# Rotation of the transposed-weight PSUM banks and a second key-major buffer for the last ten pieces of stick-breaking attention

A Trainium2 kernel in raw Bass, reviewed for correctness before it was run.

## The reference

~~~python
import jax, jax.numpy as jnp
from jax import lax
import numpy as np
D_MODEL = 1024
BATCH = 1
SEQ = 1024
DEPTH = 1
N_META = 16
BLOCK = 128
SB_HEADS = 8
SB_HEAD_DIM = 64
SB_WIDTH = SB_HEADS * SB_HEAD_DIM
HG_HEADS = 4
HG_EXPAND = 128
HG_HEAD_DIM = 128
HG_F_WIDTH = HG_HEADS * HG_EXPAND
HG_WIDTH = HG_HEADS * HG_HEAD_DIM
MIX_WIDTH = SB_WIDTH + HG_WIDTH
IN_WIDTH = 3 * SB_WIDTH + 2 * HG_F_WIDTH + 2 * HG_WIDTH
D_FF = -(-8 * D_MODEL // (3 * 256)) * 256
RMS_EPS = 1e-6
kernel_name = "hymba_stickbreak_hgrn2_hybrid"
def rmsnorm(x, g):
    xf = x.astype(jnp.float32)
    y = xf * lax.rsqrt(jnp.mean(xf * xf, axis=-1, keepdims=True) + RMS_EPS)
    return (y * g.astype(jnp.float32)).astype(x.dtype)
def group_rmsnorm(o, g, n_heads):
    B, L, W = o.shape
    of = o.astype(jnp.float32).reshape(B, L, n_heads, W // n_heads)
    of = of * lax.rsqrt(jnp.mean(of * of, axis=-1, keepdims=True) + RMS_EPS)
    return of.reshape(B, L, W) * g.astype(jnp.float32)
def split_heads(a, n_heads):
    B, L, W = a.shape
    return a.reshape(B, L, n_heads, W // n_heads).transpose(0, 2, 1, 3)
def merge_heads(a):
    B, H, L, d = a.shape
    return a.transpose(0, 2, 1, 3).reshape(B, L, H * d)
def stick_breaking_attention(q, k, v, key_valid):
    B, H, L, Dh = q.shape
    nb = L // BLOCK
    scale = Dh ** -0.5
    q_blocks = q.reshape(B, H, nb, BLOCK, Dh).transpose(2, 0, 1, 3, 4)
    key_pos = jnp.arange(L)
    def one_block(args):
        blk, qb = args
        q_pos = blk * BLOCK + jnp.arange(BLOCK)
        z = jnp.einsum('bhqd,bhkd->bhqk', qb, k).astype(jnp.float32) * scale
        visible = (key_pos[None, :] < q_pos[:, None]) & key_valid[None, :]
        log_beta = jax.nn.log_sigmoid(z)
        log_one_minus = jnp.where(visible, jax.nn.log_sigmoid(-z), 0.0)
        later = lax.cumsum(log_one_minus, axis=3, reverse=True) - log_one_minus
        w = jnp.where(visible, jnp.exp(log_beta + later), 0.0)
        return jnp.einsum('bhqk,bhkd->bhqd', w.astype(v.dtype), v)
    out = lax.map(one_block, (jnp.arange(nb), q_blocks))
    return out.transpose(1, 2, 0, 3, 4).reshape(B, H, L, Dh)
def hgrn2_chunkwise(q, k, v, log_f):
    B, H, L, Dk = q.shape
    Dv = v.shape[-1]
    nc = L // BLOCK
    def to_chunks(a):
        return a.astype(jnp.float32).reshape(B, H, nc, BLOCK, a.shape[-1]).transpose(2, 0, 1, 3, 4)
    causal = jnp.tril(jnp.ones((BLOCK, BLOCK), dtype=bool))
    def step(S, inp):
        qc, kc, vc, gc = inp
        b = jnp.cumsum(gc, axis=2)
        diff = b[:, :, :, None, :] - b[:, :, None, :, :]
        decay = jnp.exp(jnp.where(causal[:, :, None], diff, -jnp.inf))
        scores = jnp.einsum('bhtsk,bhsk->bhts', qc[:, :, :, None, :] * decay, kc)
        o = (jnp.einsum('bhts,bhsv->bhtv', scores, vc)
             + jnp.einsum('bhtk,bhkv->bhtv', qc * jnp.exp(b), S))
        b_last = b[:, :, -1:, :]
        S = (S * jnp.exp(b_last[:, :, 0, :, None])
             + jnp.einsum('bhsk,bhsv->bhkv', kc * jnp.exp(b_last - b), vc))
        return S, o
    S0 = jnp.zeros((B, H, Dk, Dv), jnp.float32)
    _, o = lax.scan(step, S0, (to_chunks(q), to_chunks(k), to_chunks(v), to_chunks(log_f)))
    return o.transpose(1, 2, 0, 3, 4).reshape(B, H, L, Dv)
def hybrid_layer(h, key_valid, lower_bound, norm1_g, w_in, sb_norm_g, hg_norm_g, w_out,
                 norm2_g, w_gate, w_up, w_down):
    dt = h.dtype
    u = rmsnorm(h, norm1_g)
    proj = u @ w_in
    cuts = np.cumsum([SB_WIDTH, SB_WIDTH, SB_WIDTH, HG_F_WIDTH, HG_F_WIDTH, HG_WIDTH])
    sb_q, sb_k, sb_v, hg_q, hg_f, hg_i, hg_g = jnp.split(proj, cuts, axis=-1)
    o_sb = stick_breaking_attention(split_heads(sb_q, SB_HEADS), split_heads(sb_k, SB_HEADS),
                                    split_heads(sb_v, SB_HEADS), key_valid)
    o_sb = group_rmsnorm(merge_heads(o_sb), sb_norm_g, SB_HEADS)
    lb = lower_bound.astype(jnp.float32)
    log_f = jnp.logaddexp(jnp.log(lb), jnp.log1p(-lb) + jax.nn.log_sigmoid(hg_f.astype(jnp.float32)))
    hg_k = -jnp.expm1(log_f)
    valid = key_valid[None, :, None]
    log_f = jnp.where(valid, log_f, 0.0)
    hg_k = jnp.where(valid, hg_k, 0.0)
    o_hg = hgrn2_chunkwise(split_heads(hg_q, HG_HEADS), split_heads(hg_k, HG_HEADS),
                           split_heads(hg_i, HG_HEADS), split_heads(log_f, HG_HEADS))
    o_hg = group_rmsnorm(merge_heads(o_hg), hg_norm_g, HG_HEADS) * jax.nn.silu(hg_g.astype(jnp.float32))
    mix = jnp.concatenate([o_sb, o_hg], axis=-1).astype(dt) @ w_out
    h = h + mix
    u2 = rmsnorm(h, norm2_g)
    ffn = (jax.nn.silu(u2 @ w_gate) * (u2 @ w_up)) @ w_down
    return h + ffn
def setup_inputs(seed: int = 0) -> dict:
    key = jax.random.key(seed)
    ks = jax.random.split(key, 16)
    f32 = jnp.float32
    nrm = lambda k, shape, s: jax.random.normal(k, shape, f32) * s
    return {
        "x": nrm(ks[0], (BATCH, SEQ, D_MODEL), 1.0),
        "meta_tokens": nrm(ks[1], (N_META, D_MODEL), 1.0),
        "norm1_g": 1.0 + nrm(ks[2], (DEPTH, D_MODEL), 0.02),
        "w_in": nrm(ks[3], (DEPTH, D_MODEL, IN_WIDTH), D_MODEL ** -0.5),
        "sb_norm_g": 1.0 + nrm(ks[4], (DEPTH, SB_WIDTH), 0.02),
        "hg_norm_g": 1.0 + nrm(ks[5], (DEPTH, HG_WIDTH), 0.02),
        "hg_lb_logits": nrm(ks[6], (DEPTH + 1, HG_F_WIDTH), 0.5),
        "w_out": nrm(ks[7], (DEPTH, MIX_WIDTH, D_MODEL), MIX_WIDTH ** -0.5),
        "norm2_g": 1.0 + nrm(ks[8], (DEPTH, D_MODEL), 0.02),
        "w_gate": nrm(ks[9], (DEPTH, D_MODEL, D_FF), D_MODEL ** -0.5),
        "w_up": nrm(ks[10], (DEPTH, D_MODEL, D_FF), D_MODEL ** -0.5),
        "w_down": nrm(ks[11], (DEPTH, D_FF, D_MODEL), D_FF ** -0.5),
        "final_norm_g": 1.0 + nrm(ks[12], (D_MODEL,), 0.02),
    }
def reference(x, meta_tokens, norm1_g, w_in, sb_norm_g, hg_norm_g, hg_lb_logits, w_out,
              norm2_g, w_gate, w_up, w_down, final_norm_g):
    B = x.shape[0]
    pad = jnp.zeros((B, BLOCK - N_META, D_MODEL), x.dtype)
    meta = jnp.broadcast_to(meta_tokens.astype(x.dtype)[None], (B, N_META, D_MODEL))
    h = jnp.concatenate([pad, meta, x], axis=1)
    L = h.shape[1]
    key_valid = jnp.arange(L) >= (BLOCK - N_META)
    lower_bounds = jnp.cumsum(jax.nn.softmax(hg_lb_logits.astype(jnp.float32), axis=0), axis=0)
    for layer in range(DEPTH):
        h = hybrid_layer(h, key_valid, lower_bounds[layer], norm1_g[layer], w_in[layer],
                         sb_norm_g[layer], hg_norm_g[layer], w_out[layer], norm2_g[layer],
                         w_gate[layer], w_up[layer], w_down[layer])
    h = rmsnorm(h, final_norm_g)
    return h[:, BLOCK:, :]
_drawn_inputs = setup_inputs
def setup_inputs(seed=0):
    import zlib
    import numpy as np
    out = dict(_drawn_inputs(seed))
    spreads = {}
    factors = {'sb_norm_g': 4.888, 'hg_norm_g': 7.726, 'norm2_g': 4.975, 'final_norm_g': 2.889}
    for name, (base, spread) in spreads.items():
        noise = np.random.default_rng([zlib.crc32(name.encode()), seed]).standard_normal(out[name].shape)
        drawn = base * np.exp(spread * noise) if base else spread * noise
        out[name] = __import__('jax').numpy.asarray(drawn.astype(out[name].dtype))
    for name, factor in factors.items():
        out[name] = (out[name] * factor).astype(out[name].dtype)
    return out
~~~

## The kernel before

This version passed the check below.

Parts that the change does not touch are left out, as marked.

~~~python
import concourse.bass as bass
from concourse import mybir
from contextlib import ExitStack
F32 = mybir.dt.float32
F32R = mybir.dt.float32r
BF16 = mybir.dt.bfloat16
I32 = mybir.dt.int32
ALU = mybir.AluOpType
ACT = mybir.ActivationFunctionType
P = 128
D = 1024
SEQ = 1024
META = 16
L = SEQ + META
KT = D // P
TT = SEQ // P
SB_HEADS, SB_DIM = 8, 64
HG_HEADS, HG_DIM = 4, 128
SB_WIDTH = SB_HEADS * SB_DIM
HG_WIDTH = HG_HEADS * HG_DIM
SBQ, SBK, SBV, HGQ, HGF, HGI, HGG = (512 * n for n in range(7))
D_FF = -(-8 * D // (3 * 256)) * 256
FG = D_FF // 256
EPS = 1e-6
SB_SCALE = SB_DIM ** -0.5
MASKED = -1e30
CW = 256
CHUNK = KT * CW
HALF = 512
UNIT = 4
LEVELS = [1, 2, 4, 8, 16, 32, 64]
# ... lines 32 to 38 left out
CUTS = {0: [0, 144], 1: [0, 272], 2: [0, 400], 3: [0, 272, 528], 4: [0, 272, 656], 5: [0, 400, 784],
        6: [0, 400, 912], 7: [0, 272, 656, 1040]}
PIECES = []
# ... lines 42 to 45 left out
OFFSETS = {1: L - 272, 2: 512}
# ... lines 47 to 55 left out
PER_PAIR = len(PIECES) // 4
# ... lines 57 to 61 left out
HALF_ENDS = [last_piece(TT * (e // 2) + 4 * (e % 2) + 3) for e in range(8)]
HEAD_USES = ["a0", "a1", "a2", "b0", "b1", "b2", "bt0", "bt1", "bm", "q0", "q1", "g0", "g1"]
PAIR_USES = HEAD_USES[:11]
NEXT_USES = ["a0", "a1", "a2", "q0", "b0", "b1", "b2", "bt0", "bt1", "bm", "q1"]
LATE_USES = ["a0", "a1", "a2", "q0", "b0", "b1", "b2", "bt0", "bm", "q1", "bt1"]
THIRDS = [slice(0, 352), slice(352, 704), slice(704, L)]
FIRST_USES = ["a0", "b0", "a1", "b1", "a2", "b2"] + HEAD_USES[6:]
USES = [(j, u) for j in range(8) for u in (FIRST_USES if j == 0 else HEAD_USES if j < 4 else
                                 PAIR_USES if j == 4 else NEXT_USES if j == 5 else LATE_USES)]
USE = {ju: n for n, ju in enumerate(USES)}
CHUNKS = []
# ... lines 73 to 79 left out
CHUNK_NO = {c[0]: n for n, c in enumerate(CHUNKS)}
CHUNK_NO["O", 2], CHUNK_NO["O", 3] = len(CHUNKS), len(CHUNKS) + 1
FIRST_FILL = {2: ["b0.0"], 3: ["b0.1"], 4: ["b1.0"], 6: ["b1.1"], 7: ["b2.0"], 8: ["b2.1"], 9: ["bt0"],
              10: ["bt1", "bm"], 12: ["q1.0"], 13: ["q1.1"]}
LATER_FILL = {2: ["a0.0"], 3: ["a0.1"], 4: ["a1.0"], 5: ["a1.1"], 6: ["a2.0"], 7: ["a2.1"], 8: ["q0.0"], 9: ["q0.1"],
              10: ["b0.0", "b0.1"], 11: ["b1.0", "b1.1"], 12: ["b2.0", "b2.1"], 13: ["bt0", "bm"],
              14: ["q1.0"], 15: ["q1.1"], 16: ["bt1"]}
FILL = {}
# ... lines 88 to 90 left out
SUMS_AT = {n + 4 - e % 2: e for e, n in enumerate(HALF_ENDS[:7])}
SPREAD_AT = {n + 2: e for n, e in SUMS_AT.items() if e < 5}
LAST_HALVES = [6, 5, 7]
CHUNKS_GU = 2 * FG
PRODUCTS = [("P1", 0), ("P2", 0), ("P1", 1), ("P2", 1), ("P5", 0), ("P5", 1), ("P6", 0), ("P3", 0), ("P7", 0),
# ... lines 96 to 100 left out
NO = {key: m for m, key in enumerate(PRODUCTS)}
LAST = {n: max(m for m, key in enumerate(PRODUCTS) if key[1] == n) for n in range(CHUNKS_GU)}
RING = 10
OUT_SEQ = [(t, c) for c in (0, 1) for t in range(4)] + [(4, 0), (4, 1)] + \
    [(t, c) for t in range(4) for c in (2, 3)] + [(4, 2), (4, 3)] + [(t, c) for t in (5, 6, 7) for c in range(4)]
OUT_NO = {g: n for n, g in enumerate(OUT_SEQ)}
ADDS = [(t, c // 2) for t, c in OUT_SEQ if c % 2]
ADD_NO = {a: n for n, a in enumerate(ADDS)}
ADD_BANK = dict(zip(ADDS, [0, 1, 2, 3, 4, 5, 6, 7, 5, 6, 7, 4, 5, 6, 7, 4]))
FF_TILES = D_FF // P
TAIL = 4
def hybrid_layer(nc, x, meta, norm1_g, w_in, sb_g, hg_g, lb_logits, w_out, norm2_g,
# ... lines 113 to 118 left out
    f_spill = nc.dram_tensor("f_spill", [D_FF, SEQ], F32).ap()
    h_spill = nc.dram_tensor("h_spill", [SEQ, D], F32).ap()
    ctx = ExitStack()
    with ctx:
        def sb(name, shape, dt=F32, stack=ctx):
            return stack.enter_context(nc.sbuf_tensor(name, shape, dt))
        def signal(name, credit=0):
            return Signal(ctx.enter_context(nc.semaphore(name)), credit)
# ... lines 127 to 152 left out
        U = UNIT * P
# ... lines 154 to 231 left out
        SETS = [(6, 7, 1), (5, 4, 0)]
        DOWN_BANKS = [2, 3, 6, 7, 1, 4, 5, 0]
# ... lines 234 to 239 left out
        ps = ctx.enter_context(nc.psum_tensor("ps", [P, 8 * HALF], F32))
        def bank(n, w=HALF, rows=P):
            return ps[0:rows, n * HALF:n * HALF + w]
        X_PARTS = [slice(0, HALF), slice(HALF, SEQ)]
        TOKEN_TILES = [slice(t * P, (t + 1) * P) for t in range(TT)]
        META_COLS = slice(SEQ, L)
        MIX_HG = SB_WIDTH // P
        KEY_HALVES = [slice(0, P // 2), slice(P // 2, P)]
        QUARTERS = [slice(32 * i, 32 * i + 32) for i in range(4)]
        UNITS = [(h, half) for h in range(HG_HEADS) for half in range(2)]
# ... lines 250 to 325 left out
        class Norm:
            def __init__(self, name, src, dst, square, a_hi, a_lo):
                self.a_hi, self.a_lo = a_hi, a_lo
                self.src, self.dst, self.square = src, dst, square
# ... lines 330 to 342 left out
            def high(self, act, t, s, rows=P):
                act.wait_ge(self.turned.sem, self.turned.done(t + 1))
                for b in range(2):
                    src = bank(2 * s + b).rearrange("p (k t) -> p k t", k=4)[:, :, 0:rows]
                    nc.scalar.activation(self.a_hi[:, 4 * b:4 * b + 4, self.cols(t, rows)], src, ACT.Copy)\
                        .then_inc(self.hi.sem, 1)
            def scale(self, dve, t, s, rows=P):
                dve.wait_ge(self.rooted.sem, self.rooted.done(t + 1))
                nc.vector.reciprocal(rstd[0:rows, s:s + 1], std[0:rows, s:s + 1]).then_inc(self.inverted.sem, 1)
                dve.wait_ge(self.inverted.sem, self.inverted.done(t + 1))
                dve.wait_ge(self.turned.sem, self.turned.free(t + 1))
                nc.vector.scalar_tensor_tensor(self.dst[0:rows, s], self.src(t, s, rows), rstd[0:rows, s:s + 1],
                                               gain[0:rows], ALU.mult, ALU.mult).then_inc(self.normed.sem, 1)
# ... lines 356 to 363 left out
            def transposes(self, pe, t, s, rows=P):
                pe.wait_ge(self.normed.sem, self.normed.done(t + 1))
                pe.wait_ge(self.lo.sem, self.lo.free(2 * t + 2))
                for k in range(KT):
                    last = nc.tensor.transpose(bank(2 * s + k // 4)[:, (k % 4) * P:(k % 4) * P + rows],
                                               self.dst[0:rows, s, k * P:(k + 1) * P], ident[0:rows, 0:rows])
                last.then_inc(self.turned.sem, 1)
        def rows_of(t):
            return P if t < TT else META
        n1 = Norm("n1", lambda t, s, rows: x_in[:, t, :] if t < TT else x_meta[:], x_norm, x_sq, act_hi, act_lo)
        def load_chunk(sp, name):
# ... lines 375 to 388 left out
            for d, src in parts:
                sp.dma_start(d, src).then_inc(w_came.sem, 16 if len(parts) == 2 else 32)
        CHUNK_HALVES = [slice(0, CHUNK // 2), slice(CHUNK // 2, CHUNK)]
        def copy_part(name, c):
# ... lines 393 to 414 left out
        def project(pe, j, u, piece=None):
# ... lines 416 to 421 left out
            if not piece:
                back = 2 if USES[n][0] < 5 else 1
                if n >= back:
                    pe.wait_ge(p_evac.sem, p_evac.done(n - back + 1))
                    if j == 5 and u == "a0":
                        pe.wait_ge(p_evac.sem, p_evac.done(n))
                if u in ("a0", "a1") and 0 < j < 5:
                    pe.wait_ge(g_silu.sem, g_silu.done(2 * j - 1 + part))
# ... lines 430 to 441 left out
            elif kind == "bt":
                pe.wait_ge(p_evac.sem, p_evac.done(USE[j, "b2"] + 1))
                for c in range(UNIT):
                    a = part * HALF + c * P
# ... lines 446 to 450 left out
        def evacuate(act, j, u):
# ... lines 452 to 472 left out
            else:
# ... lines 474 to 477 left out
                last = nc.scalar.activation(gate_buf[par][:, cols], bank(b), ACT.Sigmoid)
            last.then_inc(p_evac.sem, 1)
        def right(ap, h):
            return ap.rearrange("p (b two j) -> p b two j", two=2, j=h)[:, :, 1, :]
        def unit_scores(pe, n):
# ... lines 483 to 486 left out
            if n:
                pe.wait_ge(advanced.sem, advanced.done(4 * n))
                pe.wait_ge(o_evac.sem, o_evac.done(n))
                pe.wait_ge(h_root.sem, h_root.done(n))
            if half == 0 and head:
                pe.wait_ge(h_scaled.sem, h_scaled.done(2 * head))
            for c in range(UNIT):
                last = nc.tensor.transpose(bank(6)[:, c * P:(c + 1) * P], kd[128][:, c * P:(c + 1) * P], ident[:])
            last.then_inc(k_turned.sem, 1)
            for c in range(UNIT):
                cc = slice(half * HALF + c * P, half * HALF + (c + 1) * P)
                for rows in KEY_HALVES:
                    nc.tensor.matmul(bank(0)[rows, c * P:(c + 1) * P],
                                     bk[:, par, cc.start + rows.start:cc.start + rows.stop], bq[:, par, cc],
                                     start=True, stop=True)
            for l, h in enumerate(LEVELS):
                for c in range(UNIT):
                    keys = bk[:, par, half * HALF + c * P:half * HALF + (c + 1) * P] if h == 1 else \
                        kd[h][:, c * P:(c + 1) * P]
                    a = (l % 2) * 2 * P + c * (P // 2)
                    for rows in KEY_HALVES:
                        last = nc.tensor.matmul(bank(1 + l // 2)[rows, a:a + P // 2], keys[:, rows],
                                                right(qd[h][:, c * P:(c + 1) * P], h), start=True, stop=True)
# ... lines 510 to 590 left out
        def recurrence_scalar(act):
            def keys(n):
                act.wait_ge(k_turned.sem, k_turned.done(n + 1))
                if n:
                    act.wait_ge(h_sum.sem, h_sum.done(n))
                    if n % 2 == 0:
                        act.wait_ge(h_spread.sem, h_spread.done(n - 1))
                nc.scalar.activation(kd_nat[:], bank(6), ACT.Copy).then_inc(k_nat.sem, 1)
            def outputs(n):
                head, half = UNITS[n]
                act.wait_ge(o_done.sem, o_done.done(n + 1))
                act.wait_ge(grown.sem, grown.done(n + 1))
                nc.scalar.activation((kd_nat, scores)[n % 2][:], bank(0), ACT.Square).then_inc(h_square.sem, 1)
                nc.scalar.activation(mixed[:, MIX_HG + head, X_PARTS[half]], bank(0), ACT.Copy)\
                    .then_inc(o_evac.sem, 1)
            def roots(n):
# ... lines 607 to 611 left out
            for h in range(-1, HG_HEADS):
# ... lines 613 to 633 left out
                if j < HG_HEADS:
                    act.wait_ge(meta_turned.sem, meta_turned.done(j + 1))
                    nc.scalar.activation(meta_rows[:], bank(6, P, META), ACT.Copy).then_inc(meta_nat.sem, 1)
                    evacuate(act, j, "g0")
                else:
# ... lines 639 to 646 left out
        def tree_steps(dve, n):
            head, half = UNITS[n]
            cols = X_PARTS[half]
            q, f, k = bq[:, head % 2, cols], bf[:, head % 2, cols], bk[:, head % 2, cols]
            def stage(ins, m):
                ins.then_inc(tree.sem, 1)
# ... lines 653 to 670 left out
            for m, h in enumerate(LEVELS[1:]):
                if h == P // 2 and n:
                    dve.wait_ge(o_done.sem, o_done.done(n))
                b = U // (2 * h)
# ... lines 675 to 684 left out
        def recurrence_vector(dve):
            def place(n):
                head, half = UNITS[n]
                dve.wait_ge(scored.sem, scored.done(n + 1))
                if n:
                    dve.wait_ge(h_sum.sem, h_sum.done(n))
                if half == 0 and n:
                    dve.wait_ge(h_spread.sem, h_spread.done(n))
                nc.vector.tensor_tensor(scores[:].rearrange("p (c t) -> p c t", c=UNIT),
# ... lines 694 to 696 left out
                for b in range(4):
                    levels = min(2, len(LEVELS) - 2 * b)
                    v = "p (l c t) -> p l c t"
                    msk = level_mask[:, 2 * b:2 * b + levels, :].unsqueeze(2)\
# ... lines 701 to 705 left out
                for m, h in enumerate(LEVELS):
                    dst = right(scores[:], h)
                    src = masked[:, m * 2 * P:(m + 1) * 2 * P].rearrange("p (a j) -> p a j", j=h)
                    dve.wait_ge(placed.sem, placed.done(12 * n + 5 + m))
                    nc.vector.tensor_tensor(dst, dst, src, ALU.add).then_inc(placed.sem, 1)
                if half:
                    dve.wait_ge(o_done.sem, o_done.done(n))
# ... lines 713 to 743 left out
            def prepare(j):
                par = j % 2
                dve.wait_ge(p_evac.sem, p_evac.done(USE[j, "a2"] + 1))
                nc.vector.tensor_scalar(bf[:, par], bf[:, par], one_minus[:, j:j + 1], lower[:, j:j + 1],
                                        ALU.mult, ALU.add)
# ... lines 749 to 757 left out
                nc.vector.tensor_tensor(meta_decay[:, META:], bk[:, par, SEQ:L], meta_decay[:, 0:META],
                                        ALU.mult).then_inc(meta_k.sem, 1)
                dve.wait_ge(p_evac.sem, p_evac.done(USE[j, "q1"] + 1))
                tree_steps(dve, 2 * j)
            dve.wait_ge(fills.sem, 1)
            for h in range(-1, HG_HEADS):
# ... lines 764 to 776 left out
                    if j:
                        dve.wait_ge(o_done.sem, o_done.done(2 * j))
                    nc.vector.tensor_copy(state[:, 0], bank(6, P)).then_inc(started.sem, 1)
                if h >= 0:
                    invert(2 * h + 1)
                    widen(2 * h + 1)
                    finish(2 * h)
                for half in range(2):
                    if j < HG_HEADS:
                        n = USE[j, f"g{half}"]
                        g = gate_buf[j % 2][:, X_PARTS[half]]
                        dve.wait_ge(p_evac.sem, p_evac.done(n + 1))
                        nc.vector.tensor_tensor(g, g, bank(bank_of(n)), ALU.mult).then_inc(g_silu.sem, 1)
                if h >= 0:
                    if h == HG_HEADS - 1:
                        dve.wait_ge(g_silu.sem, g_silu.done(2 * HG_HEADS))
                    finish(2 * h + 1)
        NP = len(PIECES)
        SCALAR_COPIES = range(3 * PER_PAIR, NP - 2)
        def filling(n):
            for j, part in FILL.get(n, []):
                u, _, piece = part.partition(".")
                yield j, u, int(piece) if piece else None
        def tiles_of(n):
            return key_tiles(PIECES[n][2], PIECES[n][3])
        FILLED_BY = {n: USE[last[-1][0], last[-1][1].partition(".")[0]]
                     for n in SPREAD_AT for last in [[f for m in range(n) for f in FILL.get(m, [])]] if last}
        def turned(q, tiles=UNIT):
            return bank(4 + 2 * q, tiles * P).rearrange("p (i h q) -> p i h q", h=2, q=P // 2)
        def turned_to(q, tiles):
            return probs_t[:, :, 0:tiles * P].rearrange("p h (i q) -> p i h q", q=P)[:, :, :, KEY_HALVES[q]]
        def attention_tensor(pe):
            def score(n):
                pair, b, lo, hi, width, buf = PIECES[n]
                kv, w = pair % 2, hi - lo
                if b == 0:
                    pe.wait_ge(p_evac.sem, p_evac.done(USE[4 + pair, "q0" if pair else "q1"] + 1))
                if b == 4 and hi == width and pair:
                    pe.wait_ge(p_evac.sem, p_evac.done(USE[4 + pair, "q1"] + 1))
                if n >= 2:
                    pe.wait_ge(sig_done.sem, 2 * (n - 1))
                if n - 4 in SUMS_AT:
                    pe.wait_ge(s_root.sem, SUMS_AT[n - 4] + 1)
                if n - 2 in SUMS_AT:
                    head_norm_tensor(pe, SUMS_AT[n - 2], "sums", bank(n % 2)[:, HALF - 8:HALF])
                for q in QUARTERS:
                    for par in range(2):
                        rows = slice(64 * par, 64 * par + 64)
                        last = nc.tensor.matmul(bank(2 * par + n % 2, w)[q],
                                                bq[rows, kv, b * P + q.start:b * P + q.stop],
                                                bf[rows, kv, lo:hi], start=True, stop=hi < width)
                if hi == width:
                    for par in range(2):
                        last = nc.tensor.matmul(bank(2 * par + n % 2, w)[:, w - P:w], ident_bf[:], hidden_bf[:],
                                                start=False, stop=True)
                last.then_inc(z_done.sem, 1)
            def turn(n):
                buf, off = PIECES[n][5], OFFSETS.get(PIECES[n][1], 0)
                if n:
                    pe.wait_ge(pt_first.sem, n)
                    pe.wait_ge(pt_second.sem, n)
                for par in range(2):
                    pe.wait_ge(w_done.sem, 2 * n + par + 1)
                    for i, (col, _) in enumerate(tiles_of(n)):
                        last = [nc.tensor.transpose(turned(q)[:, i, par], probs[rows, par, buf, off + col:off + col + P],
                                                    ident[rows, rows]) for q, rows in enumerate(KEY_HALVES)]
                for ins in last:
                    ins.then_inc(t_done.sem, 1)
            def values(n):
                pair, b, lo, hi, width, _ = PIECES[n]
                tiles = tiles_of(n)
                pe.wait_ge(pt_first.sem, n + 1)
                pe.wait_ge(pt_second.sem, n + 1)
                e = 2 * pair + b // 4
                if hi == width and b % 4 == 0 and pair:
                    pe.wait_ge(p_evac.sem, p_evac.done(USE[4 + pair, "bt1" if b else "bm"] + 1))
                if hi == width and b % 4 == 0 and e:
                    pe.wait_ge(av_evac.sem, av_evac.done(e))
                for i, (_, t) in enumerate(tiles):
                    for par in range(2):
                        v = bv_meta[:, pair % 2, par * SB_DIM:(par + 1) * SB_DIM] if t == TT else \
                            bv[:, pair % 2, t * P + par * SB_DIM:t * P + (par + 1) * SB_DIM]
                        dst = ps[64 * par:64 * par + 64, 5 * HALF + (b % 4) * P:5 * HALF + (b % 4 + 1) * P]
                        last = nc.tensor.matmul(dst, v, probs_t[:, par, i * P:(i + 1) * P],
                                                start=hi == width and i == 0, stop=lo == 0 and i == len(tiles) - 1)
                if lo == 0 and b % 4 == 3:
                    last.then_inc(av_done.sem, 1)
            project(pe, HG_HEADS + 1, "q0")
            pe.wait_ge(h_mixed.sem, h_mixed.done(2 * HG_HEADS))
            score(0)
            score(1)
            for n in range(NP):
                if n + 2 < NP:
                    score(n + 2)
                if n in SPREAD_AT:
                    if n in FILLED_BY:
                        pe.wait_ge(p_evac.sem, p_evac.done(FILLED_BY[n] + 1))
                    head_norm_tensor(pe, SPREAD_AT[n], "spread", bank(7))
                if n:
                    values(n - 1)
                turn(n)
                for f in filling(n):
                    if n in SPREAD_AT:
                        pe.wait_ge(s_mixed.sem, SPREAD_AT[n] + 1)
                    project(pe, *f)
            values(NP - 1)
        def head_norm_tensor(pe, e, step, psum):
            if step == "sums":
                pe.wait_ge(s_square.sem, s_square.done(e + 1))
                for c in range(UNIT):
                    for rows in QUARTERS:
                        last = nc.tensor.matmul(psum[rows, 2 * c:2 * c + 2],
                                                squares[:, c * P + rows.start:c * P + rows.stop],
                                                ones_pair[:], start=True, stop=True)
                last.then_inc(s_sum.sem, 1)
            else:
                pe.wait_ge(s_wide.sem, s_wide.done(e + 1))
                for c in range(UNIT):
                    last = nc.tensor.transpose(psum[:, c * P:(c + 1) * P], spread[:, c * P:(c + 1) * P], ident[:])
                last.then_inc(s_spread.sem, 1)
        def kept_of(e):
            return kept[:, 8 * (e - 5):8 * (e - 5) + 8]
        WIDE = {5: spread, 6: squares, 7: probs_t[:, 0]}
        SPREAD_BANK = {5: 4, 6: 6, 7: 7}
        def last_norms_scalar(act):
            act.wait_ge(s_sum.sem, s_sum.done(8))
            nc.scalar.activation(kept_of(7), bank(7, 8), ACT.Sqrt, scale=1.0 / SB_DIM, bias=eps).then_inc(s_root.sem, 1)
            nc.scalar.activation(kept[:, 0:16], kept[:, 0:16], ACT.Sqrt, scale=1.0 / SB_DIM, bias=eps)\
# ... lines 905 to 927 left out
        def head_norm_scalar(act, e, psum):
            act.wait_ge(s_sum.sem, s_sum.done(e + 1))
            if e >= 5:
                nc.scalar.activation(kept_of(e), psum, ACT.Copy).then_inc(s_root.sem, 1)
                return
            if e:
# ... lines 934 to 951 left out
        SPLITS = [(4 + t, half) for t in range(4) for half in range(2)] + \
            [(0, 0), (0, 1), (1, 0), (1, 1), (2, 0), (3, 0), (2, 1), (3, 1)]
        SPLIT_AT = {3 * PER_PAIR + 3 + i: SPLITS[2 * i:min(2 * i + 2, 13)] for i in range(7)}
        def split_scalar(act, t, half):
            if t < 4:
                e = 2 * t + half
                act.wait_ge(s_mixed.sem, s_mixed.done(e + 1 if e < 5 else 6 + LAST_HALVES.index(e)))
            act.wait_ge(p_done.sem, p_done.done(len(USES)))
            nc.scalar.activation(tok_hi[:, t, X_PARTS[half]], mixed[:, t, X_PARTS[half]], ACT.Copy)\
                .then_inc(m_hi.sem, 1)
        def split_vector(dve, t, half):
# ... lines 963 to 965 left out
        CHUNK_AT = {10: ("A", 6), PER_PAIR: ("B", 6), PER_PAIR + 13: ("A", 7), 2 * PER_PAIR + 13: ("O", 0)}
        def attention_scalar(act):
            def sigmoids(n):
                pair, b, lo, hi, width, buf = PIECES[n]
                w, cols = hi - lo, place_of(n)
                act.wait_ge(z_done.sem, z_done.done(n + 1))
                if last_user(n) is not None:
                    act.wait_ge(t_done.sem, t_done.done(2 * last_user(n) + 2))
                for par in range(2):
                    nc.scalar.activation(beta[:, par, buf, cols], bank(2 * par + n % 2, w), ACT.Sigmoid,
                                         scale=-SB_SCALE).then_inc(beta_done.sem, 1)
                for par in range(2):
                    nc.scalar.activation(probs[:, par, buf, cols], bank(2 * par + n % 2, w), ACT.Sigmoid,
                                         scale=SB_SCALE).then_inc(sig_done.sem, 1)
            def out_evac(e):
                act.wait_ge(av_done.sem, av_done.done(e + 1))
                if e:
                    act.wait_ge(s_sum.sem, s_sum.done(e))
                nc.scalar.activation(squares, bank(5), ACT.Square).then_inc(s_square.sem, 1)
                nc.scalar.activation(mixed[:, e // 2, X_PARTS[e % 2]], bank(5), ACT.Copy).then_inc(av_evac.sem, 1)
            def evacuate_filled(n):
                for j, u, piece in filling(n):
                    if piece != 0:
                        evacuate(act, j, u)
            evacuate(act, HG_HEADS + 1, "q0")
            act.wait_ge(h_mixed.sem, h_mixed.done(2 * HG_HEADS))
            sigmoids(0)
            sigmoids(1)
            for n in range(NP):
                if n + 2 < NP:
                    sigmoids(n + 2)
                w = len(tiles_of(n))
                act.wait_ge(t_done.sem, t_done.done(2 * n + 2))
                nc.scalar.activation(turned_to(0, w), turned(0, w), ACT.Copy).then_inc(pt_first.sem, 1)
                if n in SCALAR_COPIES:
                    nc.scalar.activation(turned_to(1, w), turned(1, w), ACT.Copy).then_inc(pt_second.sem, 1)
                if n in SUMS_AT:
                    head_norm_scalar(act, SUMS_AT[n], bank(n % 2)[:, HALF - 8:HALF])
                evacuate_filled(n)
                if n - 1 in HALF_ENDS:
                    out_evac(HALF_ENDS.index(n - 1))
                for part in range(2):
                    if n - part in CHUNK_AT:
                        high_chunk(act, CHUNK_AT[n - part], None, part)
                for t, half in SPLIT_AT.get(n, []):
                    split_scalar(act, t, half)
            out_evac(7)
        def attention_vector(dve):
            def weigh(n):
                pair, b, lo, hi, width, buf = PIECES[n]
                a, z = place_of(n).start, place_of(n).stop
                for par in range(2):
                    c = beta[:, par, buf, a:z][:, ::-1]
                    dve.wait_ge(beta_done.sem, beta_done.done(2 * n + par + 1))
                    if hi == width:
                        begin = 1.0
                    else:
                        dve.wait_ge(scanned.sem, scanned.done(2 * (n - 1) + par + 1))
                        begin = beta[:, par, buf, z:z + 1]
                    nc.vector.tensor_tensor_scan(c, c, ones[:, 0:1].to_broadcast([P, hi - lo]),
                                                 begin, ALU.mult, ALU.mult).then_inc(scanned.sem, 1)
                end = z if hi < width else z - 1
                for par in range(2):
                    dve.wait_ge(scanned.sem, scanned.done(2 * n + par + 1))
                    dve.wait_ge(sig_done.sem, sig_done.done(2 * n + par + 1))
                    p_ = probs[:, par, buf, a:end]
                    nc.vector.tensor_tensor(p_, p_, beta[:, par, buf, a + 1:end + 1], ALU.mult)\
                        .then_inc(w_done.sem, 1)
            dve.wait_ge(h_mixed.sem, h_mixed.done(2 * HG_HEADS))
            weigh(0)
            weigh(1)
            for n in range(NP):
                w = len(tiles_of(n))
                if n in SPREAD_AT:
                    head_norm_finish(dve, SPREAD_AT[n], bank(7))
                if n not in SCALAR_COPIES:
                    dve.wait_ge(t_done.sem, t_done.done(2 * n + 2))
                    nc.vector.tensor_copy(turned_to(1, w), turned(1, w)).then_inc(pt_second.sem, 1)
                if SUMS_AT.get(n - 1, 5) < 5:
                    head_norm_widen(dve, SUMS_AT[n - 1])
                if n + 2 < NP:
                    weigh(n + 2)
                for part in range(2):
                    if n - 1 - part in CHUNK_AT:
                        low_chunk(dve, CHUNK_AT[n - 1 - part], part)
                for t, half in SPLIT_AT.get(n, []):
                    split_vector(dve, t, half)
        with nc.Block() as blk:
            @blk.sync
            def _(sp):
                for t in range(TT):
                    sp.dma_start(x_in[:, t], x2[t * P:(t + 1) * P, :]).then_inc(x_came[t].sem, 16)
                    if t == 3:
                        load_chunk(sp, ("A", 0))
                sp.dma_start(x_meta[:], meta).then_inc(x_came[TT].sem, 16)
                for name, _, _ in CHUNKS[1:]:
                    load_chunk(sp, name)
                load_chunk(sp, ("O", 2))
                load_chunk(sp, ("O", 3))
                def load_raw(n):
                    src = w_gate_v if n % 2 == 0 else w_up_v
                    sp.dma_start(raw[n % 2].rearrange("p (k n) -> p k n", k=KT),
                                 src[:, :, bass.ts(n // 2, CW)]).then_inc(raw_came[n % 2].sem, 16)
                def spill_h(t):
                    sp.wait_ge(o_add.sem, o_add.done(ADD_NO[t, 1] + 1))
# ... lines 1071 to 1107 left out
                load_down(1)
                sp.wait_ge(block_lo.sem, block_lo.done(len(PRODUCTS)))
                load_down(2)
                load_down(3)
# ... lines 1112 to 1125 left out
            def _(pool):
# ... lines 1127 to 1131 left out
                with nc.allow_non_contiguous_dma(reason="a gain for each partition"):
                    for dst, src in ((sbg, sb_g[0]), (hgg, hg_g[0]), (logit0, lb_logits[0]), (logit1, lb_logits[1])):
                        pool.dma_start(dst, src.rearrange("(t p) -> p t", p=P)).then_inc(consts.sem, 16)
                nc.gpsimd.memset(ones[:], 1.0)
                nc.gpsimd.memset(ones_pair[:], 1.0)
# ... lines 1137 to 1154 left out
                pool.wait_ge(n1.normed.sem, n1.normed.done(TT + 1))
                pool.wait_ge(n1.turned.sem, n1.turned.done(TT + 1))
                for h in LEVELS[1:]:
                    last = nc.gpsimd.memset(fac[h][:], 1.0)
# ... lines 1159 to 1165 left out
                pool.dma_start(gain[:], final_g.rearrange("(a n) -> a n", a=1).to_broadcast([P, D]))\
                    .then_inc(gain3.sem, 16)
                pool.wait_ge(product_done.sem, product_done.done(len(PRODUCTS)))
                for t in range(TT):
                    pool.wait_ge(x_came[t].sem, 32)
# ... lines 1171 to 1173 left out
            def _(act):
# ... lines 1175 to 1209 left out
                def block_high(m):
# ... lines 1211 to 1225 left out
                    else:
                        act.wait_ge(s4_done.sem, s4_done.done(n + 1))
                        src = raw_block(n, 1, 0)
                    nc.scalar.activation(ring(m)[0].rearrange("p (k n) -> p k n", k=UNIT), src, ACT.Copy)\
                        .then_inc(block_hi.sem, 1)
                def hold_p1(n):
                    act.wait_ge(product_done.sem, product_done.done(NO["P1", n] + 1))
                    if n >= 2:
                        act.wait_ge(weighed[0].sem, weighed[0].done(n - 1))
                    nc.scalar.activation(held[n % 2][0], bank(SETS[n % 2][0]), ACT.Copy).then_inc(p1_held.sem, 1)
                def hold_p5(n):
                    act.wait_ge(product_done.sem, product_done.done(NO["P5", n] + 1))
                    if n >= 2:
                        act.wait_ge(weighed[3].sem, weighed[3].done(n - 1))
                    nc.scalar.activation(held[n % 2][2], bank(SETS[n % 2][2]), ACT.Copy).then_inc(p5_held.sem, 1)
                def hold_u2(n):
                    act.wait_ge(product_done.sem, product_done.done(NO["P6", n] + 1))
                    if n >= 2:
                        act.wait_ge(weighed[1].sem, weighed[1].done(n - 1))
                    nc.scalar.activation(held[n % 2][1], bank(SETS[n % 2][0]), ACT.Copy).then_inc(u2_held.sem, 1)
                def gate_sigmoid(n, i):
                    if i == 0:
# ... lines 1248 to 1269 left out
                def high(t):
# ... lines 1271 to 1273 left out
                    for b, k in enumerate((K0, K1)):
                        if b or t < UNIT:
                            nc.scalar.activation(tok_hi[:, k, t * P:(t + 1) * P],
                                                 bank(2 * (t % 2) + b).rearrange("p (k n) -> p k n", k=UNIT),
                                                 ACT.Copy).then_inc(y_high.sem, 1)
                        nc.scalar.activation(turned_rows(t)[:, X_PARTS[b]], bank(2 * (t % 2) + b), ACT.Copy)\
                            .then_inc(y_kept.sem, 1)
                def high_t1(t):
                    act.wait_ge(t1_ready.sem, t1_ready.done(t + 1))
                    late = slice(HALF + t * P, HALF + (t + 1) * P)
                    nc.scalar.activation(tok_hi[:, K0, late], Y11[:, t].rearrange("p (k n) -> p k n", k=UNIT),
                                         ACT.Copy).then_inc(t1_high.sem, 1)
                def high_t(src, hi_, ready, done, t):
                    act.wait_ge(ready.sem, ready.done(t + 1))
                    nc.scalar.activation(hi_[:, :, t * P:(t + 1) * P], src[:, t].rearrange("p (k n) -> p k n", k=UNIT),
                                         ACT.Copy).then_inc(done.sem, 1)
                stats(0)
                stats(1)
# ... lines 1292 to 1321 left out
                block_high(9)
                act.wait_ge(o_proj.sem, o_proj.done(len(OUT_SEQ)))
                for t in range(3):
                    high_t(Y11, t2_hi, t2_sum, t2_high, t)
# ... lines 1326 to 1360 left out
                def f_high(q):
                    act.wait_ge(fd_came[q % 3].sem, 16 * (q // 3 + 1))
                    if q < RING:
                        act.wait_ge(product_done.sem, product_done.done(len(PRODUCTS) + q - RING + 1))
                    else:
                        step_free(q - RING)
                    nc.scalar.activation(ring(len(PRODUCTS) + q)[0], f_raw[q % 3], ACT.Copy).then_inc(fd_hi.sem, 1)
                def down_high(q):
                    act.wait_ge(wd_came[q % 4].sem, 16 * (q // 4 + 1))
                    if q < 4:
                        act.wait_ge(product_done.sem, product_done.done(NO["P5", CHUNKS_GU - 1] + 1))
                    elif q < 8:
                        act.wait_ge(product_done.sem, product_done.done(len(PRODUCTS)))
                    else:
                        step_free(q - 8)
                    nc.scalar.activation(tok_hi[:, q % 8, :], down_raw[q % 4], ACT.Copy).then_inc(wd_hi.sem, 1)
                for n in range(2, CHUNKS_GU):
                    e, gate_before, last = NO["P7", n], n % 2 == 1, n == CHUNKS_GU - 1
# ... lines 1379 to 1721 left out
            def _(pe):
                pe.sem_inc(n1.turned.sem, 2)
                pe.wait_ge(filled.sem, 2)
                for step in (0, 1, 2, 3, "a0", 4, 5, "b0", 6, 7, "a1", 8, "b1", "a2", "b2"):
                    if isinstance(step, int):
                        n1.transposes(pe, step, step % 2, rows_of(step))
                    else:
                        tiles = min(TT + 1, -(-THIRDS[int(step[1])].stop // P))
                        pe.wait_ge(n1.lo.sem, n1.lo.done(2 * tiles))
                        project(pe, 0, step)
                recurrence_tensor(pe)
# ... lines 1733 to 1748 left out
                def second_transposes(t):
# ... lines 1750 to 1758 left out
                    last.then_inc(n2_turned.sem, 1)
                pe.wait_ge(pt_first.sem, NP)
                pe.wait_ge(pt_second.sem, NP)
                pe.wait_ge(av_evac.sem, av_evac.done(8))
                for n, (t, c) in enumerate(OUT_SEQ):
# ... lines 1764 to 1895 left out
_INS = ["x", "meta_tokens", "norm1_g", "w_in", "sb_norm_g", "hg_norm_g", "hg_lb_logits", "w_out",
        "norm2_g", "w_gate", "w_up", "w_down", "final_norm_g"]
_OUTS = [((1, SEQ, D), "float32")]
def kernel(**inputs):
# ... lines 1900 to 1905 left out
    for name in _INS:
        a = _np.ascontiguousarray(inputs[name])
        arrays[f"in_{name}_dram"] = a
        args.append(nc.dram_tensor(f"in_{name}_dram", a.shape, _mybir.dt.from_np(a.dtype), kind="ExternalInput").ap())
    for i, (shape, dtype) in enumerate(_OUTS):
        dt = _mybir.dt.from_np(_np.dtype(dtype))
        args.append(nc.dram_tensor(f"out_{i}_dram", shape, dt, kind="ExternalOutput").ap())
# ... lines 1913 to 1916 left out
~~~

## The change

After the last projection has left bank 7, the final pieces of the attention loop rotate their two transposed halves through banks 4, 6 and 7 in place of the fixed pair 4 and 6. The key-major weights alternate between `probs_t` and `bq[:, 0]`, which the last head pair no longer needs. The tensor engine can then transpose piece n before it multiplies piece n-1 with the values. `turn(n)` waits for the second-half copy of piece n-2 only, so copies and matmuls overlap more.

~~~diff
--- before.py
+++ after.py
@@ -800,12 +800,20 @@
         def tiles_of(n):
             return key_tiles(PIECES[n][2], PIECES[n][3])
         FILLED_BY = {n: USE[last[-1][0], last[-1][1].partition(".")[0]]
                      for n in SPREAD_AT for last in [[f for m in range(n) for f in FILL.get(m, [])]] if last}
-        def turned(q, tiles=UNIT):
-            return bank(4 + 2 * q, tiles * P).rearrange("p (i h q) -> p i h q", h=2, q=P // 2)
-        def turned_to(q, tiles):
-            return probs_t[:, :, 0:tiles * P].rearrange("p h (i q) -> p i h q", q=P)[:, :, :, KEY_HALVES[q]]
+        ROTATED = 3 * PER_PAIR + 4
+        TURNED_BANKS = [4, 6, 7]
+        def turned_bank(n, q):
+            return TURNED_BANKS[(2 * (n - ROTATED) + q) % 3] if n >= ROTATED else 4 + 2 * q
+        def turned(n, q, tiles=UNIT):
+            return bank(turned_bank(n, q), tiles * P).rearrange("p (i h q) -> p i h q", h=2, q=P // 2)
+        def keys_of(n):
+            if n > ROTATED and (n - ROTATED) % 2:
+                return bq[:, 0].rearrange("p (h q) -> p h q", h=2)
+            return probs_t[:]
+        def turned_to(n, q, tiles):
+            return keys_of(n)[:, :, 0:tiles * P].rearrange("p h (i q) -> p i h q", q=P)[:, :, :, KEY_HALVES[q]]
         def attention_tensor(pe):
             def score(n):
                 pair, b, lo, hi, width, buf = PIECES[n]
                 kv, w = pair % 2, hi - lo
@@ -831,15 +839,17 @@
                                                 start=False, stop=True)
                 last.then_inc(z_done.sem, 1)
             def turn(n):
                 buf, off = PIECES[n][5], OFFSETS.get(PIECES[n][1], 0)
+                if n == ROTATED:
+                    pe.wait_ge(p_evac.sem, p_evac.done(len(USES)))
                 if n:
                     pe.wait_ge(pt_first.sem, n)
-                    pe.wait_ge(pt_second.sem, n)
+                    pe.wait_ge(pt_second.sem, n - 1 if n > ROTATED else n)
                 for par in range(2):
                     pe.wait_ge(w_done.sem, 2 * n + par + 1)
                     for i, (col, _) in enumerate(tiles_of(n)):
-                        last = [nc.tensor.transpose(turned(q)[:, i, par], probs[rows, par, buf, off + col:off + col + P],
+                        last = [nc.tensor.transpose(turned(n, q)[:, i, par], probs[rows, par, buf, off + col:off + col + P],
                                                     ident[rows, rows]) for q, rows in enumerate(KEY_HALVES)]
                 for ins in last:
                     ins.then_inc(t_done.sem, 1)
             def values(n):
@@ -856,9 +866,9 @@
                     for par in range(2):
                         v = bv_meta[:, pair % 2, par * SB_DIM:(par + 1) * SB_DIM] if t == TT else \
                             bv[:, pair % 2, t * P + par * SB_DIM:t * P + (par + 1) * SB_DIM]
                         dst = ps[64 * par:64 * par + 64, 5 * HALF + (b % 4) * P:5 * HALF + (b % 4 + 1) * P]
-                        last = nc.tensor.matmul(dst, v, probs_t[:, par, i * P:(i + 1) * P],
+                        last = nc.tensor.matmul(dst, v, keys_of(n)[:, par, i * P:(i + 1) * P],
                                                 start=hi == width and i == 0, stop=lo == 0 and i == len(tiles) - 1)
                 if lo == 0 and b % 4 == 3:
                     last.then_inc(av_done.sem, 1)
             project(pe, HG_HEADS + 1, "q0")
@@ -871,11 +881,14 @@
                 if n in SPREAD_AT:
                     if n in FILLED_BY:
                         pe.wait_ge(p_evac.sem, p_evac.done(FILLED_BY[n] + 1))
                     head_norm_tensor(pe, SPREAD_AT[n], "spread", bank(7))
+                if n > ROTATED:
+                    turn(n)
                 if n:
                     values(n - 1)
-                turn(n)
+                if n <= ROTATED:
+                    turn(n)
                 for f in filling(n):
                     if n in SPREAD_AT:
                         pe.wait_ge(s_mixed.sem, SPREAD_AT[n] + 1)
                     project(pe, *f)
@@ -995,11 +1008,11 @@
                 if n + 2 < NP:
                     sigmoids(n + 2)
                 w = len(tiles_of(n))
                 act.wait_ge(t_done.sem, t_done.done(2 * n + 2))
-                nc.scalar.activation(turned_to(0, w), turned(0, w), ACT.Copy).then_inc(pt_first.sem, 1)
+                nc.scalar.activation(turned_to(n, 0, w), turned(n, 0, w), ACT.Copy).then_inc(pt_first.sem, 1)
                 if n in SCALAR_COPIES:
-                    nc.scalar.activation(turned_to(1, w), turned(1, w), ACT.Copy).then_inc(pt_second.sem, 1)
+                    nc.scalar.activation(turned_to(n, 1, w), turned(n, 1, w), ACT.Copy).then_inc(pt_second.sem, 1)
                 if n in SUMS_AT:
                     head_norm_scalar(act, SUMS_AT[n], bank(n % 2)[:, HALF - 8:HALF])
                 evacuate_filled(n)
                 if n - 1 in HALF_ENDS:
@@ -1039,9 +1052,9 @@
                 if n in SPREAD_AT:
                     head_norm_finish(dve, SPREAD_AT[n], bank(7))
                 if n not in SCALAR_COPIES:
                     dve.wait_ge(t_done.sem, t_done.done(2 * n + 2))
-                    nc.vector.tensor_copy(turned_to(1, w), turned(1, w)).then_inc(pt_second.sem, 1)
+                    nc.vector.tensor_copy(turned_to(n, 1, w), turned(n, 1, w)).then_inc(pt_second.sem, 1)
                 if SUMS_AT.get(n - 1, 5) < 5:
                     head_norm_widen(dve, SUMS_AT[n - 1])
                 if n + 2 < NP:
                     weigh(n + 2)
~~~

## The check

The check is the build for the chip, then a run in the instruction-level simulator with its race detector on. The run must end, and the outputs must be finite and agree with the reference within bounds. The ways it can end:

A. it passes
B. a data race: two accesses to the same memory (SBUF, PSUM or DRAM) that nothing orders, a PSUM bank conflict among them
C. a semaphore race: a wait that different increments can meet, or an increment or clear that is not ordered with a wait and can change what the wait sees
D. deadlock or hang: instructions wait on each other for ever, whether the build finds the cycle, the simulator stops, or the run times out
E. NaN or inf turns up in an output or on the way
F. wrong values: finite, but they differ from the reference by more than the check allows
G. a read of memory that was never written or still holds another tile's data, or an access out of bounds
H. the build refuses the kernel: no space, an operand or instruction that the hardware rules do not allow, or a check of the builder such as low-precision accumulation
I. the chip stops the program with an error

## The review, before the run

**Numbers.** `CUTS` gives 14 pieces per pair, so `PER_PAIR` = 14, `NP` = 56 and `ROTATED` = 46. `SCALAR_COPIES` = range(42, 54). ScalarE therefore makes the second-half copies of 42 to 53, and VectorE those of 54 and 55.

**PSUM banks.** (q0, q1) is (4,6) at 46, (7,4) at 47, (6,7) at 48, (4,6) at 49, then repeats with period three.
- The q0 bank of piece n last held q1 of n-2, except the fresh bank 7 at 47. `n - 1 if n > ROTATED else n` counts through n-2, which is the right number.
- The q1 bank of piece n last held q0 of n-1. `pt_first >= n` covers it.
- At 46 both waits are still n, so the change-over is closed.

**Bank 7.** The last fill is `bt1` of j = 7 at n = 44 (2·14 + 16), and the last spread in the loop is at 38. `p_evac.done(len(USES))` at 46 covers the fill. The `e = 7` sums in bank 7 follow `values(55)`, which waits for all 56 copies on both semaphores.

**Key buffers.** Even offsets use `probs_t`, odd ones `bq[:, 0]`. A copy of n overwrites what `values(n-2)` read. That call precedes `turn(n)` in PE order, and the copy waits for `t_done`. Pair 3 scores with `kv` = 1 and no fill writes `bq[:, 0]` in pair 3. The split into h = 2 leaves at least the 512 columns needed. The declaration of `bq`, and anything sharing its bytes later, is not shown.

**Progress.** `out_evac(6)` at ACT trip 47 needs `values(46)`, which now follows `turn(47)`. `turn(47)` needs only `pt_first` 47, `pt_second` 46 and `w_done`. `values(47)` needs `av_evac` 7, from the same ACT trip 47. No cycle appears.

**Least trusted: `pt_second` where its producer changes from ScalarE to VectorE.** The old `turn(54)` waited for `pt_second >= 54`, so ScalarE's copy of 53 was finished before VectorE could begin 54. The new `turn(54)` waits for only 53.
- ScalarE does `pt_first` (53) and then the second copy of 53, from bank 4. Once `pt_first` reaches 54, PE may run `turn(54)` into banks 6 and 7.
- `t_done` = 110 then releases VectorE's `tensor_copy` of 54 from bank 7. Nothing in that path waits for ScalarE's second copy of 53.
- `weigh(55)` does not help. Its sigmoids come earlier on ScalarE than both copies of 53.
- The two increments that take `pt_second` from 53 to 55 are therefore unordered. `values(53)` waits for `pt_second >= n + 1` = 54, and either increment can meet it. If VectorE's came first, PE would read half of `bq[:, 0]` before ScalarE wrote it.
- `turn(55)` also has a wait of 54 before it overwrites bank 4. There `pt_first >= 55` comes from a later instruction on the same in-order ScalarE queue, so that bank is covered.

The Trainium skill's architecture overview says engines run in parallel and synchronise only through semaphores, so likely timing supplies no edge. In practice ScalarE's copy probably finishes first and the values come out right. A race detector should still object to the count. Separate semaphores per producer, or a full wait at 54, would close it.

**Numerics.** The arithmetic and the accumulation order in bank 5 are unchanged. The transposes write other banks, so the accumulation flags in bank 5 are not disturbed. Every half that the matmuls read is written, provided the semaphore means what it should.

Chances: A 16%, B 13%, C 63%, D 2%, E 1%, F 2%, G 1%, H 2%, I 0%.

Forecast: C.

## The result

The version failed with a semaphore race.

~~~text
SemaphoreRace: DVE (I-4339) increments semaphore 151:pt_second from 54 to 55 and is not ordered after PE (I-10929)'s wait for it >= 54, which can be met by Activation (I-1544) (incremented it to 54) and also by this update: on hardware the wait may pass after either.
~~~

## The repair

A later version passed the same check. Against the failing version:

~~~diff
--- before.py
+++ after.py
@@ -796,18 +796,19 @@
         def filling(n):
             for j, part in FILL.get(n, []):
                 u, _, piece = part.partition(".")
                 yield j, u, int(piece) if piece else None
         def tiles_of(n):
             return key_tiles(PIECES[n][2], PIECES[n][3])
         FILLED_BY = {n: USE[last[-1][0], last[-1][1].partition(".")[0]]
                      for n in SPREAD_AT for last in [[f for m in range(n) for f in FILL.get(m, [])]] if last}
         ROTATED = 3 * PER_PAIR + 4
+        EARLY = range(ROTATED + 1, NP - 2)
         TURNED_BANKS = [4, 6, 7]
         def turned_bank(n, q):
             return TURNED_BANKS[(2 * (n - ROTATED) + q) % 3] if n >= ROTATED else 4 + 2 * q
         def turned(n, q, tiles=UNIT):
             return bank(turned_bank(n, q), tiles * P).rearrange("p (i h q) -> p i h q", h=2, q=P // 2)
         def keys_of(n):
             if n > ROTATED and (n - ROTATED) % 2:
                 return bq[:, 0].rearrange("p (h q) -> p h q", h=2)
             return probs_t[:]
@@ -838,19 +839,19 @@
                         last = nc.tensor.matmul(bank(2 * par + n % 2, w)[:, w - P:w], ident_bf[:], hidden_bf[:],
                                                 start=False, stop=True)
                 last.then_inc(z_done.sem, 1)
             def turn(n):
                 buf, off = PIECES[n][5], OFFSETS.get(PIECES[n][1], 0)
                 if n == ROTATED:
                     pe.wait_ge(p_evac.sem, p_evac.done(len(USES)))
                 if n:
                     pe.wait_ge(pt_first.sem, n)
-                    pe.wait_ge(pt_second.sem, n - 1 if n > ROTATED else n)
+                    pe.wait_ge(pt_second.sem, n - 1 if n in EARLY else n)
                 for par in range(2):
                     pe.wait_ge(w_done.sem, 2 * n + par + 1)
                     for i, (col, _) in enumerate(tiles_of(n)):
                         last = [nc.tensor.transpose(turned(n, q)[:, i, par], probs[rows, par, buf, off + col:off + col + P],
                                                     ident[rows, rows]) for q, rows in enumerate(KEY_HALVES)]
                 for ins in last:
                     ins.then_inc(t_done.sem, 1)
             def values(n):
                 pair, b, lo, hi, width, _ = PIECES[n]
@@ -876,23 +877,23 @@
             score(0)
             score(1)
             for n in range(NP):
                 if n + 2 < NP:
                     score(n + 2)
                 if n in SPREAD_AT:
                     if n in FILLED_BY:
                         pe.wait_ge(p_evac.sem, p_evac.done(FILLED_BY[n] + 1))
                     head_norm_tensor(pe, SPREAD_AT[n], "spread", bank(7))
-                if n > ROTATED:
+                if n in EARLY:
                     turn(n)
                 if n:
                     values(n - 1)
-                if n <= ROTATED:
+                if n not in EARLY:
                     turn(n)
                 for f in filling(n):
                     if n in SPREAD_AT:
                         pe.wait_ge(s_mixed.sem, SPREAD_AT[n] + 1)
                     project(pe, *f)
             values(NP - 1)
         def head_norm_tensor(pe, e, step, psum):
             if step == "sums":
                 pe.wait_ge(s_square.sem, s_square.done(e + 1))
~~~

## Which parts matter

Each of these was run through the same check:

- only the part of the repair at lines 805 to 805 (from `TURNED_BANKS = [4, 6, 7]`) of the failing version: failed with a semaphore race, as before
- the repair without its part at lines 847 to 847 (from `pe.wait_ge(pt_second.sem, n - 1 if n > ROTATED else n)`) of the failing version: passed the check
- the repair without its part at lines 885 to 885 (from `if n > ROTATED:`) of the failing version: failed with a data race ("PsumBankConflict: PSUM bank conflict (core 0): Activation READ(ps) and the earlier PE WRITE(ps) both use PSUM bank 6, partitions 0-31, and nothing orders them: the earlier instruction is PE instruction #4363 and engine Activation is only synchronized with PE instructions through #4350. Two engines may not access one 2048-byte PSUM bank within the same 32-partition quadrant at the same time, reads included and whether or not their bytes overlap (here partitions 0-127 on PE and 0-127 on Activation): the bank is one single-ported RAM per partition and the h")
- the repair without its part at lines 889 to 889 (from `if n <= ROTATED:`) of the failing version: deadlocked ("DeadlockException: Deadlock detected! / simulate(): machine quiescent with 14 timeline(s) still parked — deadlock: /   core 0 I-105: parked on SemWait { wait: SyncWait { sync_type: semaphore, id: 117, ant_name: Some("w_low"), wait_mode: sem_ge_imm, wait_value: Some(16), wait_reg: None }, receive_overhead_ns: 0 }")

## Why

**The fault.** `pt_second` counts the second-half copies. The pieces in `SCALAR_COPIES` (42 to 53, with `NP` = 56 and `PER_PAIR` = 14) are copied by ScalarE, and the others by VectorE. The count goes from 53 to 54 with ScalarE's copy of 53 and from 54 to 55 with VectorE's copy of 54. These are the two increments in the message.

Before the change, trip 54 of the tensor loop ran `values(53)` first, with its `pe.wait_ge(pt_second.sem, n + 1)` = 54. Then came `turn(54)`, which again waited for 54. VectorE's copy of 54 needs `t_done` at 2·54 + 2 = 110, and only `turn(54)` brings it there. The copy therefore followed the wait for 54.

The change undid both orders:

- `if n > ROTATED:` puts `turn(54)` in front of `values(53)`.
- `n - 1 if n > ROTATED else n` makes `turn(54)` wait only for 53.

`turn(54)` can now start once ScalarE has made the first-half copy of 53 (`pt_first` 54), with the second-half copy of 53 still to come. It raises `t_done` to 110, and VectorE may copy 54 and increment `pt_second`. PE then reaches a wait for 54. Either ScalarE's copy of 53 or VectorE's copy of 54 can satisfy it, as the message says.

Two PE waits have the value 54: the one in `values(53)` and, in the failing version, the one in `turn(55)`. The message does not say which is I-10929.

**The repair.** `EARLY` is 47 to 53. Pieces 54 and 55 go back to being turned after `values(n - 1)`. `values(53)` then waits for 54 before `turn(54)` is issued, so VectorE's copy of 54 cannot come before that wait has passed. Only ScalarE can satisfy it. This is a real order between the instructions, so it cures the fault and does not merely hide it.

**What the partial runs decide.**

- The definition of `EARLY` alone changes nothing, since no line uses it. It failed as before.
- Without the change to the wait, the version passed. That line is not needed: when `turn(54)` and `turn(55)` come late, the waits for 54 and 55 in `values(53)` and `values(54)` already stand before them in PE order.
- The two changed conditions are one edit and must go together. With the old `if n > ROTATED:` kept, pieces 54 and 55 are turned twice. The first `turn(54)` releases ScalarE's read of bank 6 while the second writes bank 6 again, (2·8 + 0) % 3 selecting bank 6. That fits the conflict reported there, although the report names no trip.
- With the old `if n <= ROTATED:` kept, 54 and 55 are never turned. PE passes trip 54 without `turn(54)` and comes to `values(54)` in trip 55, which waits for `pt_first` 55. ScalarE's trip 54 must first see `t_done` at 110 before it can give that increment, and no instruction supplies it. The printed line shows only one parked waiter, on `w_low`. How that one hangs on this chain is not shown.

**Not settled.** Moving only 54 and leaving 55 early was not run. Keeping the early turn with a full wait at 54, or giving each producer its own semaphore, was not run either.

## On a chip

It could do harm: if VectorE's copy of 54 finished before ScalarE's second copy of 53, `values(53)` could read a half of `bq[:, 0]` that still holds piece 51, and the output could be silently wrong. By the code this needs ScalarE's second copy to be slower than the transposes of 54 plus a VectorE copy, which looks unlikely but which nothing orders. This rests on the code and on the skill's architecture overview, by which engines are ordered only by semaphores; no chip run is shown.

## The review in hindsight

The review forecast the right letter and the right place. The deciding step was to follow `pt_second` to the piece where its producer changes: "The two increments that take `pt_second` from 53 to 55 are therefore unordered." It found them from `SCALAR_COPIES` ending at 53, the wait reduced to 53, and `t_done` = 110 releasing VectorE.

One step is right but incomplete. "The old `turn(54)` waited for `pt_second >= 54`, so ScalarE's copy of 53 was finished before VectorE could begin 54" names that wait alone. In the old code `values(53)` also stood in front of `turn(54)` and waited for 54 itself. The run that kept the reduced wait but restored the statement order passed, so the order of the two calls is enough.

The suggested cures, "Separate semaphores per producer, or a full wait at 54", leave out this reordering, which is what the repair used. Neither suggestion was run.

## What to carry to other kernels

Where one semaphore counts increments from two engines in turn, check every wait near the piece at which the producer changes: the next producer must not be able to increment the semaphore before the wait for the last producer's count has passed, unless its increment is ordered after the last producer's increments. When a change reorders two steps on the waiting engine, look for waits inside the step that moved later, because they may have held back the other producer. When two conditions split one call between an early and a late place, change them together: the partial runs here turned a mismatch into a bank conflict one way and a deadlock the other.
